# A change to a kernel

A Trainium2 kernel in raw Bass. Each change is traced through the code before it is run; then its result is given, and at the end why.

## The inputs

From the reference program:

~~~python
D_MODEL = 1024
BATCH = 1
SEQ = 256
DEPTH = 2
N_MIXERS = 2
N_CONV_LAYERS = (DEPTH + 1) // 2
N_SSD_LAYERS = DEPTH // 2
RMS_EPS = 1e-6
FFN_RESIDUAL_WEIGHT = 0.5
D_FF = 2816
SC_WIDTH = 3
SSD_EXPAND = 2
D_INNER = SSD_EXPAND * D_MODEL
SSD_HEAD_DIM = 64
SSD_HEADS = D_INNER // SSD_HEAD_DIM
SSD_GROUPS = 8
SSD_HPG = SSD_HEADS // SSD_GROUPS
D_STATE = 128
SSD_CONV_WIDTH = 4
SSD_CONV_DIM = D_INNER + 2 * SSD_GROUPS * D_STATE
SSD_IN_DIM = D_INNER + SSD_CONV_DIM + SSD_HEADS
SSD_CHUNK = 128
N_MEM = 256
XA_HEADS = 4
XA_HEAD_DIM = D_MODEL // XA_HEADS
kernel_name = "hybrid_shortconv_ssd_macaron_memxattn"
~~~

The reference program's inputs, by name, type and shape:

~~~text
x: float32 [1, 256, 1024]
mem: float32 [1, 256, 1024]
ffn_norm: float32 [2, 2, 1024]
ffn_w_gate_up: float32 [2, 2, 1024, 5632]
ffn_w_down: float32 [2, 2, 2816, 1024]
mix_norm: float32 [2, 1024]
conv_w_in: float32 [1, 1024, 3072]
conv_kernel: float32 [1, 3, 1024]
conv_w_out: float32 [1, 1024, 1024]
ssd_w_in: float32 [1, 1024, 6176]
ssd_conv_kernel: float32 [1, 4, 4096]
ssd_conv_bias: float32 [1, 4096]
ssd_dt_bias: float32 [1, 32]
ssd_a_log: float32 [1, 32]
ssd_d_skip: float32 [1, 32]
ssd_gate_norm: float32 [1, 2048]
ssd_w_out: float32 [1, 2048, 1024]
xa_norm: float32 [2, 1024]
xa_mem_norm: float32 [2, 1024]
xa_w_q: float32 [2, 1024, 1024]
xa_w_kv: float32 [2, 1024, 2048]
xa_w_o: float32 [2, 1024, 1024]
final_norm: float32 [1024]
~~~

## The kernel

This version passes the check below. Parts that the changes do not touch are left out, as marked.

~~~python
from contextlib import ExitStack
import numpy as np
import concourse.bass as bass
from concourse import mybir
F32 = mybir.dt.float32
F32R = mybir.dt.float32r
ALU = mybir.AluOpType
ACT = mybir.ActivationFunctionType
AX = mybir.AxisListType
P = 128
SEQ = 256
D_MODEL = 1024
KT = D_MODEL // P
D_FF = 2816
FT = D_FF // P
# ... lines 16 to 18 left out
GROUPS = 8
# ... lines 20 to 23 left out
D_INNER = SSD_HEADS * HD
IT = D_INNER // P
GW = D_INNER // GROUPS
EPS = 1e-6
# ... lines 28 to 30 left out
AHEAD = 3
HALF_W = UNIT_W // 2
X_CHUNKS = [(0, 1), (1, 2), (2, 4), (4, 6), (6, 8)]
N_NORMS = 11
C_GAIN = 0
C_EYE = C_GAIN + N_NORMS * KT
C_CONVK = C_EYE + P
C_SSDK = C_CONVK + KT * 3
# ... lines 39 to 45 left out
C_ALL = C_PICK + SSD_HEADS
# ... lines 47 to 66 left out
def trunk(nc, x_t, mem_t, small, w_gu, w_down, w_conv_in, w_conv_out, w_z, w_xbc, w_dt, w_ssd_out,
# ... lines 68 to 72 left out
    with ExitStack() as ctx:
        def sb(name, shape, dt=F32):
            return ctx.enter_context(nc.sbuf_tensor(name, shape, dt))
# ... lines 76 to 86 left out
        a_hi, a_lo, a_lo_at = a[:, 0], a[:, 1], a_hi_at + 4 * FT * SEQ
# ... lines 88 to 112 left out
        cst = sb("cst", [P, C_ALL])
        ones = sb("ones", [P, P])
# ... lines 115 to 120 left out
        acc = [sb(f"acc{i}", [P, SEQ]) for i in range(2)]
# ... lines 122 to 128 left out
        b_nat = [f32_at(f"b_nat{i}", P, at_ + 4 * UNIT_W) for i, at_ in enumerate((w_hi_at[0], w_lo_at[0]))]
        state = f32_at("state", GW, w_hi_at[2] + 4 * UNIT_W)
        xn = sb("xn", [P, 2, GW])
        xd = sb("xd", [P, 2, GW])
        normed = [t[:, i] for t in (t1_all, t2_all, gate_all, xd) for i in range(2)]
        y_off, xs = t1
# ... lines 135 to 143 stand in the diff
            c0 = UNIT_W + SEQ + i % 2 * 2 * H
            d[n] = raw[:, i // 2, c0:c0 + 2 * H].rearrange("p (c h) -> p c h", c=2)
        a_exp, e_acum, dsd, rest = (sb(n, [P, H]) for n in ("a_exp", "e_acum", "dsd", "rest"))
        da = corr[1][:, :].rearrange("p (c h) -> p c h", c=2)
        tri = cst[:, C_TRI:C_TRI + P]
        bank = [ctx.enter_context(nc.psum_tensor(f"bank{i}", [P, 512], F32)) for i in range(8)]
        mem_in, gain_in, cst_in = sem("mem_in"), sem("gain_in"), sem("cst_in")
        x_in = {k0: sem(f"x_in{k0}") for k0, _ in X_CHUNKS}
# ... lines 152 to 155 left out
        unit_done = sem("unit_done")
        evac = [sem(f"evac{b}") for b in range(4)]
# ... lines 158 to 160 left out
        x_ready = sem("x_ready")
        hhi_ready, h_ready = sem("hhi_ready"), sem("h_ready")
        sq_ready, ssq_step, mem_step = sem("sq_ready"), sem("ssq_step"), sem("mem_step")
# ... lines 164 to 182 left out
        yoff_ready, ysum_ready, rmsy_ready = sem("yoff_ready"), sem("ysum_ready"), sem("rmsy_ready")
        y_done, yo_done, zs_ready, y_ready, ysq_ready, yn_ready = (
            sem(n) for n in ("y_done", "yo_done", "zs_ready", "y_ready", "ysq_ready", "yn_ready"))
# ... lines 186 to 188 left out
        def at_least(eng, s, value):
            if isinstance(value, int) and value <= 0:
                return
            eng.wait_ge(s, value)
# ... lines 193 to 196 left out
        def bank_use(phase, t, banks=4):
# ... lines 198 to 205 left out
                pair_count += KT if name in X_COUNT else units
            if name == "down2":
                pair_first["dt"] = pair_count
                pair_count += 1
# ... lines 210 to 215 stand in the diff
            b, use = bank_use(phase, k)
            return evac[b], use + 1
        FINAL_BANKS = ((2, 3), (5, 6))
        H_FIRST = [KT * b for b in range(LAST_NORM)]
        H_NORMED = 8
        PAIRS = GROUPS * HPG // 2
        DECAY_BANKS = (5, 6, 4, 7)
        def decays_by(s):
# ... lines 224 to 230 stand in the diff
                  "yoff": 12, "square": 13, "root": 14, "yn": 15, "yt": 16, "a_rest": 17}
        due = {}
        for stage, after in STEADY.items():
            for g in range(GROUPS):
                due[stage, TAIL.get(stage, {}).get(g, 4 * g + after)] = g
        block = ctx.enter_context(nc.Block())
        @block.sync
        def _(sp):
            def load(n, src, i=0):
                at_least(sp, lo_ready, n - SLOTS + 1 + SLOTS * i)
                sp.dma_start(raw[:, n % SLOTS, 0:width[n]], src).then_inc(landed[n % SLOTS], 16)
            def load_x(k0, k1):
# ... lines 243 to 255 stand in the diff
                for n in range(SLOTS, 3 * SLOTS):
                    load(n, w[n])
                    if n >= 2 * SLOTS:
                        k0 = 2 * (n - 2 * SLOTS)
                        sp.dma_start(mem[:, k0:k0 + 2, :], mem_t[:, k0:k0 + 2, :]).then_inc(mem_in, 16)
                sp.dma_start(cst[:, C_CONVK:C_ALL], small[:, C_CONVK:C_ALL]).then_inc(cst_in, 16)
# ... lines 262 to 277 left out
            for name, units, _ in PHASES:
# ... lines 279 to 284 left out
                if name == "ssd_out":
                    sp.dma_start(mem[:, :, :], mem_t).then_inc(mem_in, 16)
            for c in range(2):
                cols = slice(c * 512, c * 512 + 512)
                sp.wait_ge(out_ready, c + 1)
                sp.dma_start(out_t[:, 0, cols], final[:, 0, cols]).then_inc(out_landed, 16)
                if c == 0:
                    sp.wait_ge(out_ready_act, 1)
                    sp.dma_start(out_t[:, 1, cols], final[:, 1, cols]).then_inc(out_landed, 16)
            sp.wait_ge(out_landed, 16 * 4)
        @block.scalar
        def _(act):
            def copy(out, in_, scale=1.0):
                return nc.scalar.activation(out, in_, ACT.Copy, scale=scale)
            def split(n, i=0):
                if n >= n_units:
                    return
                s = n % SLOTS
                act.wait_ge(landed[s], 16 * (n // SLOTS + 1) + 16 * i)
                at_least(act, unit_done, n - SLOTS + 1 + SLOTS * i)
                copy(w_hi[s][:, 0:width[n]], raw[:, s, 0:width[n]]).then_inc(hi_ready, 1)
            def norm(b):
                act.wait_ge(spread_done, SS_INDEX[b] + 1)
                spread = bank[4][:, 0:SEQ]
                if b == "mem":
                    copy(rms_mem[:, :], spread).then_inc(rms_ready, 1)
                elif b in (2, 6):
                    copy(rms_k[:, :], spread, HEAD_W ** -0.5).then_inc(rms_ready, 1)
                elif b == NORM_MIX0:
                    nc.scalar.activation(rms_k[:, :], spread, ACT.Square)
                    copy(rms[:, :], spread).then_inc(rms_ready, 1)
                elif b == NORM_MIX1:
                    copy(rms[:, :], spread).then_inc(rms_ready, 1)
                else:
                    copy(rms_k[:, :], spread, 0.5)
                    copy(rms[:, :], spread).then_inc(rms_ready, 1)
            def square(b, k):
                at_least(act, ssq_step, ADDS * b + (max(k - 3, 1) if k >= 3 else 0))
                if k == 1:
                    at_least(act, ss_done, SS_INDEX[b])
                nc.scalar.activation(sq[k % 3][:, :], x[:, k, :], ACT.Square).then_inc(sq_ready, 1)
            def new_h(b, k):
                copy(h_hi[:, k, :], x[:, k, :], gain(b, k)).then_inc(hhi_ready, 1)
            def a_part(j, count, src, signal, i=None):
                act.wait_ge(*signal)
                copy(a_hi[:, j, :], src).then_inc(ahi_ready, 1)
            def corr_copy(b, k, n, i=0):
                act.wait_ge(unit_done, n + 1 + 4 * i)
                copy(corr[k % 2][:, :], bank[b][:, SEQ:]).then_inc(corr_ready, 1)
            def ffn_post(f, u, s, i, out):
                q = s // 2
                act.wait_ge(t_ready, 2 * FT * f + u + 1 + 4 * i)
                if s % 2 == 0:
                    nc.scalar.activation(gate[q][:, :], t1[q][:, :], ACT.Silu).then_inc(silu_ready, 1)
                else:
                    copy(out, t2[q][:, :]).then_inc(ahi_ready, 1)
            def ffn(f):
                n0 = first[f"gu{f}"]
# ... lines 343 to 361 stand in the diff
                    corr_copy(1, 1, n0 + 1)
                    split(n0 + 1 + AHEAD)
                    norm({1: 3, 2: 4, 3: 7}[f])
                    ffn_post(f, 0, 0, 0, None)
                    corr_copy(2, 2, n0 + 2)
                    split(n0 + 2 + AHEAD)
                    ffn_post(f, 1, 1, 0, a_hi[:, 0, :])
# ... lines 369 to 375 stand in the diff
                        ffn_post(f, s - 1, (s - 1) % 4, i, a_hi[:, bass.ds(j, 1), :].rearrange("p a n -> p (a n)"))
                        split(n0 + s + AHEAD, i)
                for s in range(4):
                    u = 4 * (turns - 1) + s
                    corr_copy(s, u, n0 + u)
                    ffn_post(f, u - 1, (s - 1) % 4, 0, a_hi[:, (u - 1) // 2, :])
# ... lines 382 to 384 left out
            def project_out(phase, per_tile):
                n0 = first[phase]
                for k in range(KT):
                    for u in range(per_tile):
                        split(n0 + per_tile * k + u + AHEAD)
# ... lines 390 to 396 stand in the diff
                    act.wait_ge(*x_signal(phase, k))
                    if b <= 7:
                        new_h(b, k)
                    square(b, k)
                    if b == NORM_FINAL:
                        copy(mem[:, k, :], x[:, k, :], gain(b, k)).then_inc(scaled, 1)
            def conv():
                n0 = first["conv_in"]
                for t in range(3 * KT):
# ... lines 406 to 408 left out
                    if t % 3 == 2:
                        b, use = bank_use("conv_in", t)
                        act.wait_ge(evac[b], use + 1)
                        copy(a_hi[:, t // 3, :], t2[t // 3 % 2][:, :]).then_inc(ahi_ready, 1)
                project_out("conv_out", 1)
            def attention(layer):
                n0 = first[f"q{layer}"]
                for s in range(24):
# ... lines 417 to 424 left out
                    for h in range(HEADS):
                        if s == 11 + 2 * h:
                            act.wait_ge(max_ready, HEADS * layer + h + 1)
                            for tt in range(2):
                                nc.scalar.activation(probs[h][:, tt, :], bank[5][:, tt * 256:tt * 256 + 256], ACT.Exp,
                                                     bias=neg_mx[:, tt:tt + 1], accum_out=tot[:, tt:tt + 1]).then_inc(exp_ready, 1)
                        if s == 19 + 2 * h:
                            o_part(layer, h)
                    if s < KT:
                        if s + 2 < KT:
                            new_mem(layer, s + 2)
                        b, use = bank_use(f"q{layer}", s)
                        act.wait_ge(evac[b], use + 1)
                        copy(a_hi[:, KT + s, :], t2[s % 2][:, :]).then_inc(ahi_ready, 1)
                    elif s < 2 * KT:
                        b, use = bank_use(f"k{layer}", s - KT)
                        act.wait_ge(evac[b], use + 1)
                        copy(k_hi[:, s - KT, :], gate[s % 2][:, :]).then_inc(kv_hi, 1)
                    elif s % 2:
                        act.wait_ge(unit_done, n0 + s + 1)
                        c = (s - 2 * KT) // 2
                        for mt in range(2):
                            copy(v_hi[:, mt, c * 256:c * 256 + 256], bank[2 * (c % 2) + mt][:, 0:256],
                                 rms_mem_n[:, mt:mt + 1]).then_inc(kv_hi, 1)
# ... lines 449 to 459 left out
            def o_part(layer, h):
                act.wait_ge(o_done, HEADS * layer + h + 1)
                copy(a_hi[:, 2 * h:2 * h + 2, :], bank[7][:, 0:512].rearrange("p (a n) -> p a n", a=2)).then_inc(ohi_ready, 1)
# ... lines 463 to 467 left out
            def evict_z(c):
                act.wait_ge(unit_done, first["z"] + 4 * c + 4)
                for tt in range(2):
                    b = 2 * (c % 2) + tt
                    copy(z[:, tt, c * 512:c * 512 + 512], bank[b][:, :], rms_n[:, tt:tt + 1]).then_inc(evac[b], 1)
            def normed_hi(k):
                act.wait_ge(normed_ready, k + 1)
                copy(a_hi[:, H_NORMED + k, :], normed[k]).then_inc(nhi_ready, 1)
            def ssd():
# ... lines 477 to 480 left out
                for s in range(16):
                    split(nz + s + AHEAD)
                    if s == 2:
                        norm(NORM_MIX1)
                        act.wait_ge(dt_x, 1)
                        nc.scalar.activation(d["e"][:, :, :], d["abs"][:, :, :], ACT.Exp, scale=-1.0).then_inc(dt_e, 1)
                        nc.scalar.activation(a_exp[:, :], cst[:, C_ALOG:C_ALOG + H], ACT.Exp).then_inc(dt_e, 1)
# ... lines 488 to 491 left out
                    if s == 4:
# ... lines 493 to 495 left out
                        copy(rows[0:2 * H, :], acc[0][0:2 * H, :]).then_inc(row_lo, 1)
                        nc.scalar.activation(e_acum[:, :], d["nacum"][:, 1, :], ACT.Exp, scale=-1.0).then_inc(acum_exp, 1)
# ... lines 498 to 507 left out
                for t in range(SSD_STEPS):
# ... lines 509 to 511 left out
                    if ("a_rest", t) in due:
                        g = due["a_rest", t]
                        act.wait_ge(yt_done, g + 1)
                        for u in range(2):
                            j = 2 * g + u
                            copy(a_hi[:, j, :], bank[5][:, u * SEQ:u * SEQ + SEQ], col(C_GATE, j)).then_inc(yhi_ready, 1)
                    if G < GROUPS:
                        act.wait_ge(unit_done, nx + t + 1)
                        at_least(act, xbc_ready, t - 1)
                        nc.scalar.activation(acc[t % 2][:, :], bank[q][:, 0:SEQ], ACT.Identity, bias=col(C_SSDB, t),
                                             scale=col(C_SSDK, 4 * t + 3)).then_inc(conv_begun, 1)
                    if 0 < t <= 4 * GROUPS:
                        silu_xbc(*divmod(t - 1, 4))
                    if ("state", t) in due:
# ... lines 526 to 528 left out
                        copy(state, bank[4][:, 0:GW]).then_inc(st_ready, 1)
# ... lines 530 to 550 left out
                    if ("zs", t) in due:
                        g = due["zs", t]
                        at_least(act, y_ready, g)
                        nc.scalar.activation(zs[:, :, :], z[:, :, g * GW:g * GW + GW], ACT.Silu).then_inc(zs_ready, 1)
# ... lines 555 to 566 stand in the diff
                    new_h(OUT_NORM["ssd_out"], k)
                    square(OUT_NORM["ssd_out"], k)
            def silu_xbc(G, q):
                b, use = bank_use("xbc", q)
                act.wait_ge(evac[b], use + G + 1)
                if q == 0:
                    at_least(act, cb_done, 2 * G)
                elif q == 1:
                    at_least(act, yo_done, G - 2)
                else:
# ... lines 577 to 582 stand in the diff
            nc.scalar.dma_start(raw[:, 0, HALF_W:UNIT_W], w_gu[0][0][:, HALF_W:UNIT_W]).then_inc(landed[0], 16)
            def half_split(n, part):
                if part == 0:
                    act.wait_ge(half_in[n], 16)
# ... lines 587 to 590 left out
            act.wait_ge(gain_in, 16)
            for k in range(KT):
                if k in x_in:
                    act.wait_ge(x_in[k], 16)
                new_h(0, k)
                if k in (0, 1):
                    half_split(0, k)
                if k in (3, 5):
                    half_split(1, (k - 3) // 2)
            split(2)
# ... lines 601 to 608 stand in the diff
            copy(pick[:, :], cst[:, C_PICK:C_PICK + SSD_HEADS]).then_inc(consts, 1)
            attention(0)
            ffn(1)
            ffn(2)
# ... lines 613 to 617 left out
            for c in range(2):
                cols = slice(c * 512, c * 512 + 512)
                copy(final[:, 1, cols], bank[FINAL_BANKS[1][c]][:, :], rms_n[:, 1:2]).then_inc(out_ready_act, 1)
# ... lines 621 to 623 left out
        def _(dve):
            chain = [0]
            def step(ins):
                chain[0] += 1
                ins.then_inc(dve_step, 1)
                dve.wait_ge(dve_step, chain[0])
            def tt(out, a, b, op=ALU.mult):
                return nc.vector.tensor_tensor(out, a, b, op)
# ... lines 632 to 635 left out
            def split(n, i=0):
                if n >= n_units:
                    return
                s = n % SLOTS
                dve.wait_ge(hi_ready, n + 1 + SLOTS * i)
                rest_of(w_lo[s][:, 0:width[n]], raw[:, s, 0:width[n]], w_hi[s][:, 0:width[n]]).then_inc(lo_ready, 1)
# ... lines 642 to 644 left out
            def inverse_root(r, v, sums, w, share):
                i32 = mybir.dt.int32
                step(nc.vector.tensor_scalar(v, sums, share, EPS, ALU.mult, ALU.add))
                step(nc.vector.tensor_scalar(r.bitcast(i32), v.bitcast(i32), -0.5, float(0x5f3759df), ALU.mult, ALU.add))
                for i in range(3):
                    step(stt(w, r, -0.5, v))
                    step(tt(w, w, r))
                    ins = stt(r, w, 1.5, r, op0=ALU.add)
                    if i < 2:
                        step(ins)
                return ins
            def norm(b, out=None):
                dve.wait_ge(ss_done, SS_INDEX[b] + 1)
                inverse_root((rms_n if out is None else out)[:, :], var_n[:, :], bank[4][:, 256:260].rearrange("p (a b) -> p a b", a=2)[:, :, 0],
                             root_n[:, :], 1.0 / D_MODEL).then_inc(rms_n_ready, 1)
            def ffn_sum(f, u, s, i, j):
                q = s // 2
                b, use = bank_use(f"gu{f}", u)
                dve.wait_ge(corr_ready, pair_first[f"gu{f}"] + u + 1 + 4 * i)
                if s % 2 == 0:
                    at_least(dve, silu_ready, FT * f + j - 1)
                else:
                    at_least(dve, a_ready, FFN_A[f] + j - 1)
                out = t1[q] if s % 2 == 0 else t2[q]
                tt(out[:, :], bank[b][:, 0:SEQ], corr[s % 2][:, :], ALU.add).then_inc(evac[b], 1)
            def ffn_mult(f, u, s, i, j):
                q = s // 2
                b, use = bank_use(f"gu{f}", u)
                dve.wait_ge(evac[b], use + 1 + i)
                if s % 2 == 0:
                    tt(t1[q][:, :], t1[q][:, :], rms[:, :]).then_inc(t_ready, 1)
                else:
                    dve.wait_ge(silu_ready, FT * f + j + 1)
                    tt(t2[q][:, :], t2[q][:, :], gate[q][:, :]).then_inc(t_ready, 1)
            def ffn_unit(f, u, s, i, j):
                ffn_sum(f, u, s, i, j)
                ffn_mult(f, u, s, i, j)
                split(first[f"gu{f}"] + u + AHEAD, i)
            def ffn(f):
                n0 = first[f"gu{f}"]
# ... lines 685 to 704 stand in the diff
                    ffn_mult(f, 0, 0, 0, 0)
                    ffn_sum(f, 2, 2, 0, 1)
                    ffn_mult(f, 1, 1, 0, 0)
# ... lines 708 to 714 stand in the diff
                    ffn_unit(f, 4 * (turns - 1) + s, s, 0, 2 * (turns - 1) + s // 2)
                if f == 0:
                    norm("mem", rms_mem_n)
                project_out(f"down{f}", 2, 2, rms_k)
            def project_out(phase, per_tile, banks, scale):
                n0 = first[phase]
                for k in range(KT):
# ... lines 722 to 728 stand in the diff
                        step(tt(acc[k % 2][:, :], acc[k % 2][:, :], scale[:, :]))
                        tt(x[:, k, :], x[:, k, :], acc[k % 2][:, :], ALU.add).then_inc(x_ready, 1)
                    elif scale is not None:
                        dve.wait_ge(unit_done, n0 + k + 1)
                        tt(acc[k % 2][:, :], bank[b][:, 0:SEQ], scale[:, :]).then_inc(evac[b], 1)
                        dve.wait_ge(evac[b], use + 1)
                        tt(x[:, k, :], x[:, k, :], acc[k % 2][:, :], ALU.add).then_inc(x_ready, 1)
                    else:
                        dve.wait_ge(unit_done, n0 + k + 1)
                        tt(x[:, k, :], bank[b][:, 0:SEQ], x[:, k, :], ALU.add).then_inc(evac[b], 1)
# ... lines 739 to 744 left out
            def conv():
                n0 = first["conv_in"]
                for t in range(3 * KT):
# ... lines 748 to 753 left out
                    b, use = bank_use("conv_in", t)
                    dve.wait_ge(unit_done, n0 + t + 1)
                    if q == 0:
                        tt(t1[0][:, :], bank[b][:, 0:SEQ], rms_k[:, :]).then_inc(evac[b], 1)
                        if t:
                            split(n0 + t + AHEAD)
                        dve.wait_ge(evac[b], use + 1)
                    elif q == 1:
                        tt(padded[:, 2:2 + SEQ], bank[b][:, 0:SEQ], t1[0][:, :]).then_inc(evac[b], 1)
                        if t > 1:
                            split(n0 + t + AHEAD)
                        dve.wait_ge(evac[b], use + 1)
# ... lines 766 to 768 left out
                    else:
                        at_least(dve, a_ready, CONV_A + j - 1)
                        tt(t2[j % 2][:, :], bank[b][:, 0:SEQ], acc[0][:, :]).then_inc(evac[b], 1)
                        split(n0 + t + AHEAD)
                project_out("conv_out", 1, 4, rms)
            def softmax_max(layer, h):
# ... lines 775 to 778 left out
                nc.vector.tensor_scalar(neg_mx[:, :], mx[:, :], -1.0, None, ALU.mult).then_inc(max_ready, 1)
            def softmax_norm(layer, h):
                dve.wait_ge(exp_ready, 2 * (HEADS * layer + h) + 2)
                step(nc.vector.reciprocal(inv_tot[:, :], tot[:, :]))
                for t in range(2):
                    nc.vector.tensor_scalar(probs[h][:, t, :], probs[h][:, t, :], inv_tot[:, t:t + 1], None,
                                            ALU.mult).then_inc(probs_ready, 1)
# ... lines 786 to 788 left out
            def o_part(layer, h):
                dve.wait_ge(ohi_ready, HEADS * layer + h + 1)
                rest_of(a_lo[:, 2 * h:2 * h + 2, :], bank[7][:, :].rearrange("p (a n) -> p a n", a=2),
                        a_hi[:, 2 * h:2 * h + 2, :]).then_inc(o_ready, 1)
            def attention(layer):
                n0 = first[f"q{layer}"]
                for s in range(24):
# ... lines 796 to 807 left out
                    if s < KT:
                        dve.wait_ge(unit_done, n0 + s + 1)
                        b, use = bank_use(f"q{layer}", s)
                        at_least(dve, a_ready, Q_A[layer] + s - 1)
                        tt(t2[s % 2][:, :], bank[b][:, 0:SEQ], rms_k[:, :]).then_inc(evac[b], 1)
# ... lines 813 to 855 left out
            def dt_chain():
                dve.wait_ge(dt_e, 2)
                nc.vector.tensor_scalar(d["u"][:, :, :], d["e"][:, :, :], 1.0, None, ALU.add).then_inc(dt_u, 1)
# ... lines 859 to 869 left out
            def acum_chain():
                dve.wait_ge(acum_done, 1)
                nc.vector.tensor_scalar(d["nacum"][:, :, :], bank[7][:, 256:256 + 2 * H].rearrange("p (c h) -> p c h", c=2),
                                        -1.0, None, ALU.mult).then_inc(acum_ready, 1)
                dve.wait_ge(acum_ready, 1)
                tt(rest[:, :], bank[7][:, 256 + 2 * H:256 + 3 * H], d["nacum"][:, 0, :], ALU.add).then_inc(acum_ready, 1)
                dve.wait_ge(row_hi, 1)
                rest_of(acc[0][:, :], bank[7][:, 0:SEQ], rows[:, :]).then_inc(row_rest, 1)
                dve.wait_ge(row_lo, 1)
                rest_of(rows[H:2 * H, :], acc[0][H:2 * H, :], rows[H:2 * H, :]).then_inc(rows_ready, 1)
# ... lines 880 to 889 left out
            def ssd():
# ... lines 891 to 893 left out
                tt(acc[1][:, :], bank[7][:, 0:SEQ], corr[0][:, :], ALU.add).then_inc(dt_sum, 1)
# ... lines 895 to 918 left out
                for t in range(SSD_STEPS):
                    G, q = divmod(t, 4)
                    if ("a_rest", t) in due:
                        g = due["a_rest", t]
                        dve.wait_ge(yhi_ready, 2 * g + 2)
                        for u in range(2):
                            j = 2 * g + u
                            stt(a_lo[:, j, :], bank[5][:, u * SEQ:u * SEQ + SEQ], col(C_GATE, j),
                                a_hi[:, j, :].bitcast(F32), op1=ALU.subtract).then_inc(yt_ready, 1)
                    if ("yoff", t) in due:
# ... lines 929 to 933 left out
                        if g >= LATE:
                            dve.wait_ge(yoff_ready, g + 1)
                            dve.wait_ge(y_added, g + 1)
                            tt(y[g % 2][:, 1, :], y[g % 2][:, 1, :], y_off, ALU.add).then_inc(ysum_ready, 1)
                            dve.wait_ge(ysum_ready, g + 1)
                            dve.wait_ge(zs_ready, g + 1)
# ... lines 940 to 954 stand in the diff
                        o = acc[t % 2]
                        for w in range(3):
                            late = 3 - w
                            ins = stt(o[:, late:SEQ], bank[q][:, 0:SEQ - late], col(C_SSDK, 4 * t + w), o[:, late:SEQ], op1=ALU.add)
                            if w < 2:
                                step(ins)
                            else:
                                ins.then_inc(evac[q], 1)
                    if t < SSD_UNITS and q == 3:
                        split(nx + t + AHEAD)
                    if ("y_add", t) in due:
# ... lines 966 to 969 left out
                        tt(y[g % 2][:, :, :], bank[7][:, :].rearrange("p (a n) -> p a n", a=2), xd[:, :, :], ALU.add).then_inc(y_added, 1)
# ... lines 971 to 990 left out
                for k in range(KT):
                    dve.wait_ge(unit_done, nx + SSD_UNITS + k + 1)
                    b, use = bank_use("ssd_out", k)
                    tt(x[:, k, :], bank[b][:, k // 4 * SEQ:k // 4 * SEQ + SEQ], x[:, k, :], ALU.add).then_inc(evac[b], 1)
                    split(nx + SSD_UNITS + k + AHEAD)
                    new_h(OUT_NORM["ssd_out"], k)
            nc.vector.memset(ones[:, :], 1.0).then_inc(ones_set, 1)
# ... lines 998 to 1005 left out
            dve.wait_ge(gain_in, 16)
            for k in range(KT):
                if k in x_in:
                    dve.wait_ge(x_in[k], 16)
# ... lines 1010 to 1027 left out
            for c in range(2):
                cols = slice(c * 512, c * 512 + 512)
                nc.vector.tensor_scalar(final[:, 0, cols], bank[FINAL_BANKS[0][c]][:, :], rms_n[:, 0:1], None, ALU.mult).then_inc(out_ready, 1)
        @block.gpsimd
        def _(pool):
            steps = [0]
            chain = [0]
            def add_squares(b):
                for k in range(1, KT - 1):
                    pool.wait_ge(sq_ready, KT * b + k + 1)
# ... lines 1038 to 1040 left out
                    nc.gpsimd.tensor_tensor(ssq[:, :], first_term[:, :], sq[k % 3][:, :], ALU.add).then_inc(ssq_step, 1)
            def mem_square(i):
                pool.wait_ge(mem_step, 2 * i)
                src = mem[:, bass.ds(i - 1, 1), :].rearrange("p a n -> p (a n)")
                nc.gpsimd.tensor_tensor(mem_sq[:, :], src, src, ALU.mult).then_inc(mem_step, 1)
                pool.wait_ge(mem_step, 2 * i + 1)
                nc.gpsimd.tensor_tensor(mem_ssq[:, :], mem_ssq[:, :], mem_sq[:, :], ALU.add).then_inc(mem_step, 1)
            def a_part(j, count, src):
                pool.wait_ge(ahi_ready, count + 1)
                nc.gpsimd.tensor_tensor(j(a_lo), src, j(a_hi).bitcast(F32), ALU.subtract).then_inc(a_ready, 1)
# ... lines 1051 to 1064 left out
                project_out(f"down{f}")
            def project_out(phase):
                add_squares(OUT_NORM[phase])
            def attention(layer):
# ... lines 1069 to 1082 stand in the diff
                    step(nc.gpsimd.tensor_tensor(w, w, r, ALU.mult))
                    step(nc.gpsimd.tensor_scalar(w, w, -0.5, 1.5, ALU.mult, ALU.add))
                    step(nc.gpsimd.tensor_tensor(r, w, r, ALU.mult), rmsy_ready if i == 2 else pool_step)
            def ssd():
                for k in range(KT):
                    pool.wait_ge(nhi_ready, k + 1)
                    nc.gpsimd.tensor_tensor(a_lo[:, H_NORMED + k, :], normed[k], a_hi[:, H_NORMED + k, :].bitcast(F32), ALU.subtract).then_inc(nh_ready, 1)
                for t in range(SSD_STEPS):
                    if ("yoff", t) in due:
                        g = due["yoff", t]
                        if g >= LATE:
                            continue
                        pool.wait_ge(yoff_ready, g + 1)
                        pool.wait_ge(y_added, g + 1)
                        nc.gpsimd.tensor_tensor(y[g % 2][:, 1, :], y[g % 2][:, 1, :], y_off, ALU.add).then_inc(ysum_ready, 1)
# ... lines 1098 to 1108 stand in the diff
            for k in range(KT):
                a_part(lambda t, k=k: t[:, k, :], CONV_A + k, t2[k % 2][:, :])
            project_out("conv_out")
            attention(0)
# ... lines 1113 to 1118 left out
        def _(pe):
            def mm(out, lhs, rhs, start, stop, check=False):
                return nc.tensor.matmul(out, lhs, rhs, start=start, stop=stop, skip_group_check=check)
# ... lines 1122 to 1133 left out
            def half(out, k):
                return out[:, k // 4 * SEQ:k // 4 * SEQ + SEQ]
            def unit(n, out, blocks, k0, r, start, stop, i=0, ready=None, check=False, part=None):
# ... lines 1137 to 1144 left out
                if k == blocks - 1:
                    ins.then_inc(unit_done, 1)
            def pair_unit(n, out, blocks, k0, r, start, stop, i=0, ready=None, part=None):
# ... lines 1148 to 1151 left out
                if ks[-1] == blocks - 1:
                    ins.then_inc(unit_done, 1)
            def half_units():
                for t, part in ((0, range(4)), (1, range(4)), (0, range(4, 6)), (1, range(4, 6)), (0, range(6, KT)), (1, range(6, KT))):
# ... lines 1156 to 1160 left out
                    if part[-1] == KT - 1:
                        ins.then_inc(unit_done, 1)
            def opening(one_unit, name, b):
# ... lines 1164 to 1181 left out
                one_unit(first[name] + 3, free(name, 3), KT, 0, h, True, True)
            def norm_sums(b):
                at_least(pe, rms_ready, SS_INDEX[b])
                if b == "mem":
                    pe.wait_ge(mem_step, 2 * KT + 2)
# ... lines 1187 to 1197 stand in the diff
                source = rms_mem_n if b == "mem" else rms_n
                for t in range(2):
                    ins = nc.tensor.transpose(bank[4][:, t * P:t * P + P], source[:, t:t + 1].broadcast_to((P, P)), cst[:, C_EYE:C_EYE + P])
                ins.then_inc(spread_done, 1)
            def free(phase, t, banks=4, i=0):
                b, use = bank_use(phase, t, banks)
                at_least(pe, evac[b], use + i)
                return bank[b]
            def ffn(f):
# ... lines 1207 to 1214 left out
                half = FT // 2
                def pair(i, ready):
                    for t in range(2):
                        out = free(name, t, 2, i)
                        for u in range(2):
                            pair_unit(n0 + 2 * t + u, out, half, u * half, a, u == 0, u == 1, i, ready if t == 0 else None)
                if f == 0:
                    norm_sums("mem")
# ... lines 1223 to 1230 stand in the diff
                    unit(first[name] + t, free(name, t), KT, 0, h, True, True)
            def scores(h):
                for t in range(2):
                    for k in range(2):
                        lq = slice(t * P, t * P + P)
# ... lines 1236 to 1255 left out
            def natural_unit(n, outs, k0, l_hi, l_lo, start, stop, ready=None):
# ... lines 1257 to 1266 left out
                ins.then_inc(unit_done, 1)
# ... lines 1268 to 1300 left out
            def output_tile(layer, t, k0, k1):
# ... lines 1302 to 1311 left out
                if k1 == KT:
                    ins.then_inc(unit_done, 1)
            def wait_v(layer, h):
                for mt in range(2):
                    vb, use = bank_use(f"v{layer}", 2 * h + mt)
# ... lines 1317 to 1347 left out
            def ssd():
# ... lines 1349 to 1352 left out
                for s in range(16):
# ... lines 1354 to 1369 left out
                    if s == 3:
# ... lines 1371 to 1374 left out
                        mm(bank[7][:, 256 + 2 * H:256 + 3 * H], ones[:, :], da[:, 0, 0:H], True, True).then_inc(acum_done, 1)
# ... lines 1376 to 1379 left out
                for t in range(SSD_STEPS):
# ... lines 1381 to 1393 left out
                    if 0 <= g < GROUPS and q == 0:
# ... lines 1395 to 1403 left out
                        nc.tensor.transpose(bank[6][:, 256:384], act_xbc[0][:, 0:P], cst[:, C_EYE:C_EYE + P]).then_inc(cb_done, 1)
                    if t == SSD_UNITS:
                        second_halves(range(1), range(KT - 2))
                    if ("yt", t) in due:
                        g = due["yt", t]
                        pe.wait_ge(yn_ready, 2 * g + 2)
# ... lines 1410 to 1417 left out
                    if ("y", t) in due:
# ... lines 1419 to 1423 left out
                        mm(bank[4][:, 0:GW], b_nat[g % 2], xs, True, True).then_inc(state_done, 1)
# ... lines 1425 to 1432 left out
                    if ("yo", t) in due:
                        g = due["yo", t]
                        pe.wait_ge(st_ready, g + 1)
                        mm(bank[4][:, 256:512], c_t[g % 3][:, P:2 * P], state, True, True).then_inc(yo_done, 1)
                    g = G - 1
                    if 0 <= g < GROUPS and q == 1:
                        pe.wait_ge(xbc_ready, 4 * g + 4)
                        at_least(pe, yt_ready, 2 * (g - 2))
                        for c in range(2):
                            for u in range(2):
                                ins = nc.tensor.transpose(bank[5][:, c * 256 + u * P:c * 256 + u * P + P],
                                                          act_xbc[2 + u][:, c * P:c * P + P], cst[:, C_EYE:C_EYE + P])
                        ins.then_inc(xt_done, 1)
                second_halves(range(1, 3), range(KT - 2))
# ... lines 1447 to 1453 stand in the diff
            project("conv_in", NORM_MIX0, 3 * KT)
            for t in range(KT):
                unit(first["conv_out"] + t, free("conv_out", t), KT, 0, a, True, True,
                     ready=(a_ready, CONV_A) if t == 0 else None)
# ... lines 1458 to 1469 left out
            for b in FINAL_BANKS[0]:
                pe.wait_ge(evac[b], uses["down3"][b])
# ... lines 1472 to 1492 left out
def kernel(**inputs):
# ... lines 1494 to 1501 left out
    ones = np.ones((P, P), np.float32)
# ... lines 1503 to 1505 left out
    small = np.concatenate([
# ... lines 1507 to 1538 left out
~~~

## The check

Each version is built for the chip and then run in the instruction-level simulator with its race detector on. The run must end, and the outputs must be finite and agree with the reference within bounds. A version can fail by a data race, a semaphore race, a deadlock, NaN or inf, wrong values, a read of memory that it has not written, or a refusal by the build. The simulator fills memory that was never written with NaN and refuses most reads of bytes that still belong to an earlier tile. The race detector takes semaphore waits and drains, with what follows from them, as order. Queue order serves between TensorE's matmuls and transposes, except in the row-tile case below; on another engine it does not order a compute instruction's write after an earlier compute instruction's read, whatever the distance. It also counts as data races, when nothing orders them, two engines on one PSUM bank and 32-partition quadrant, reads included; two matmuls from different row tiles of one tiling mode into one bank and quadrant; and two Pool instructions in which different Q7 cores both read or both write the same 16 partitions, the cores being counted from each operand's start partition. A wait on an engine's compute instruction covers its earlier compute instructions. Most reads of SBUF or PSUM bytes last written under another tensor's name are refused, padding included.

## Change 1, to the kernel above

~~~diff
--- before.py
+++ after.py
@@ -135,9 +135,9 @@
         y = [t2_all, sb("y1", [P, 2, GW])]
         sq_y, zs = sq[2], gate_all
         mem_sq, mem_ssq = acc
-        var_y, rms_y = sb("var_y", [P, 2]), sb("rms_y", [P, 2])
-        rms_n, rms_mem_n, var_n, root_n, sum_y, root_y = (
-            sb(n, [P, 2]) for n in ("rms_n", "rms_mem_n", "var_n", "root_n", "sum_y", "root_y"))
+        var_y, rms_y, sum_y = (sb(n, [P, 2, 2]) for n in ("var_y", "rms_y", "sum_y"))
+        rms_n, rms_mem_n, var_n, root_n = (sb(n, [P, 2]) for n in ("rms_n", "rms_mem_n", "var_n", "root_n"))
+        root_y = sb("root_y", [P, 2, 2])
         H = SSD_HEADS
         d = {n: sb("dt_" + n, [P, 2, H]) for n in ("sp", "nacum")}
         for i, n in enumerate(("x", "abs", "e", "u", "ln", "c", "inv")):
@@ -210,6 +210,7 @@
         OUT_NORM = {"down0": 1, "conv_out": 2, "o0": 3, "down1": 4, "down2": 5, "ssd_out": 6, "o1": 7, "down3": 8}
         SS_INDEX = {0: 0, "mem": 1, 1: 2, 2: 3, 3: 4, 4: 5, 5: 6, 6: 7, 7: 8, 8: 9}
         ADDS = KT - 2
+        LAST_TILE = ("down3", KT - 1)
         def x_signal(phase, k):
             if phase in X_COUNT:
                 return x_ready, X_COUNT[phase] + k + 1
@@ -224,7 +225,7 @@
             return 0 if s < 5 else min(PAIRS, s - 4 if s < 12 else 2 * s - 15)
         SSD_UNITS = 4 * GROUPS + KT
         SSD_STEPS = SSD_UNITS + 2
-        LATE = 5
+        LATE, LAST_ROOT = 5, 7
         TAIL = {"y": {7: 35}, "zs": {7: 36}, "state": {7: 36}, "y_add": {7: 36}, "yo": {6: 34, 7: 36}, "yoff": {6: 35, 7: 37},
                 "square": {6: 36, 7: 38}, "root": {6: 37, 7: 38}, "yn": {5: 34, 6: 37, 7: 38}, "yt": {5: 35, 6: 38, 7: 39}, "a_rest": {5: 36, 6: 39, 7: 40}}
         STEADY = {"cb": 4, "xt": 5, "b_nat": 5, "m0": 5, "m1": 6, "xn": 6, "y": 9, "zs": 9, "state": 10, "y_add": 10, "yo": 11,
@@ -243,13 +244,13 @@
                 sp.dma_start(x[:, k0:k1, :], x_t[:, k0:k1, :]).then_inc(x_in[k0], 16)
             def load_start(w):
                 load_x(0, 1)
-                sp.dma_start(cst[:, 0:C_EYE], small[:, 0:C_EYE]).then_inc(gain_in, 16)
                 load_x(1, 2)
                 load_x(2, 4)
                 sp.dma_start(raw[:, 1, 0:HALF_W], w[1][:, 0:HALF_W]).then_inc(half_in[1], 16)
                 load_x(4, 6)
                 load_x(6, 8)
                 sp.dma_start(raw[:, 1, HALF_W:UNIT_W], w[1][:, HALF_W:UNIT_W]).then_inc(landed[1], 16)
+                sp.wait_ge(x_in[2], 16)
                 for n in range(2, SLOTS):
                     load(n, w[n])
                 sp.dma_start(cst[:, C_EYE:C_CONVK], small[:, C_EYE:C_CONVK]).then_inc(eye_in, 16)
@@ -343,19 +344,29 @@
                 turns = FT // 2
                 if f == 0:
                     corr_copy(0, 0, n0)
+                    square(0, 4)
+                    split(4)
+                    square(0, 5)
                     corr_copy(1, 1, n0 + 1)
-                    split(n0 + 1 + AHEAD)
+                    square(0, 6)
+                    split(5)
+                    square(0, 7)
                     act.wait_ge(evac[0], 1)
                     corr_copy(2, 2, n0 + 2)
-                    split(n0 + 2 + AHEAD)
+                    split(6)
                     act.wait_ge(evac[1], 1)
                     corr_copy(3, 3, n0 + 3)
                     nc.scalar.activation(tot[:, 0:1], ones[:, 0:1], ACT.Silu)
-                    split(n0 + 3 + AHEAD)
                     norm(0)
+                    split(7)
                     ffn_post(f, 0, 0, 0, None)
                     ffn_post(f, 1, 1, 0, a_hi[:, 0, :])
                     ffn_post(f, 2, 2, 0, None)
+                    for u in range(4, 8):
+                        corr_copy(u % 4, u, n0 + u)
+                        ffn_post(f, u - 1, (u - 1) % 4, 0, a_hi[:, (u - 1) // 2, :])
+                        if u > 4:
+                            split(u + AHEAD)
                 else:
                     split(n0 + AHEAD)
                     corr_copy(0, 0, n0)
@@ -369,7 +380,7 @@
                     corr_copy(3, 3, n0 + 3)
                     ffn_post(f, 2, 2, 0, None)
                     split(n0 + 3 + AHEAD)
-                with act.Fori(1, turns - 1) as i:
+                with act.Fori(1 if f else 2, turns - 1) as i:
                     for s in range(4):
                         corr_copy(s, s, n0 + s, i)
                         j = 2 * i + (s - 1) // 2
@@ -390,7 +401,7 @@
                     if phase == "down0" and k == 1:
                         norm("mem")
                     b = OUT_NORM[phase]
-                    if per_tile == 2:
+                    if per_tile == 2 and (phase, k) != LAST_TILE:
                         corr_copy(k % 2, k, n0 + 2 * k + 1)
                     if phase[0] == "o" and k == 0:
                         nc.scalar.activation(tot[:, 0:1], ones[:, 0:1], ACT.Silu)
@@ -555,12 +566,12 @@
                     if ("square", t) in due:
                         g = due["square", t]
                         act.wait_ge(y_ready, g + 1)
-                        at_least(act, rmsy_ready, g)
+                        at_least(act, rmsy_ready, g - 1)
                         for c in range(2):
                             if g or c:
                                 act.wait_ge(ysq_ready, 2 * g + c)
                             nc.scalar.activation(sq_y[:, :], y[g % 2][:, c, :], ACT.Square,
-                                                 accum_out=sum_y[:, c:c + 1]).then_inc(ysq_ready, 1)
+                                                 accum_out=sum_y[:, g % 2, c:c + 1]).then_inc(ysq_ready, 1)
                 for k in range(KT):
                     split(nx + SSD_UNITS + k + AHEAD)
                     act.wait_ge(*x_signal("ssd_out", k))
@@ -577,6 +588,7 @@
                     at_least(act, xt_done, G)
                 out = c_t[G % 3] if q == 1 else act_xbc[q]
                 nc.scalar.activation(out, acc[q % 2][:, :], ACT.Silu).then_inc(xbc_ready, 1)
+            nc.scalar.dma_start(cst[:, 0:C_EYE], small[:, 0:C_EYE]).then_inc(gain_in, 16)
             nc.scalar.dma_start(raw[:, 0, 0:HALF_W], w_gu[0][0][:, 0:HALF_W]).then_inc(half_in[0], 16)
             act.wait_ge(ones_set, 1)
             copy(corr[0][:, 0:P], ones[:, :])
@@ -601,8 +613,7 @@
             for k in range(3):
                 square(0, k)
             split(3)
-            for k in range(3, KT):
-                square(0, k)
+            square(0, 3)
             ffn(0)
             conv()
             act.wait_ge(cst_in, 16)
@@ -685,20 +696,25 @@
                 turns = FT // 2
                 split(n0 + AHEAD)
                 ffn_sum(f, 0, 0, 0, 0)
-                ffn_sum(f, 1, 1, 0, 0)
                 if f == 0:
-                    split(n0 + 1 + AHEAD)
+                    split(4)
+                    ffn_sum(f, 1, 1, 0, 0)
+                    split(5)
                     ffn_sum(f, 2, 2, 0, 1)
-                    split(n0 + 2 + AHEAD)
+                    norm(0)
+                    split(6)
                     ffn_sum(f, 3, 3, 0, 1)
-                    norm(0)
-                    split(n0 + 3 + AHEAD)
+                    split(7)
                     dve.wait_ge(rms_ready, SS_INDEX[0] + 1)
-                    ffn_mult(f, 0, 0, 0, 0)
-                    ffn_mult(f, 1, 1, 0, 0)
-                    ffn_mult(f, 2, 2, 0, 1)
-                    ffn_mult(f, 3, 3, 0, 1)
+                    for u in range(4):
+                        ffn_mult(f, u, u, 0, u // 2)
+                    for u in range(4, 8):
+                        ffn_sum(f, u, u % 4, 0, u // 2)
+                        ffn_mult(f, u, u % 4, 0, u // 2)
+                        if u > 4:
+                            split(u + AHEAD)
                 else:
+                    ffn_sum(f, 1, 1, 0, 0)
                     norm({1: 3, 2: 4, 3: 7}[f])
                     split(n0 + 1 + AHEAD)
                     dve.wait_ge(rms_ready, SS_INDEX[{1: 3, 2: 4, 3: 7}[f]] + 1)
@@ -708,7 +724,7 @@
                     split(n0 + 2 + AHEAD)
                     ffn_mult(f, 2, 2, 0, 1)
                     ffn_unit(f, 3, 3, 0, 1)
-                with dve.Fori(1, turns - 1) as i:
+                with dve.Fori(1 if f else 2, turns - 1) as i:
                     for s in range(4):
                         ffn_unit(f, s, s, i, 2 * i + s // 2)
                 for s in range(4):
@@ -722,7 +738,12 @@
                     if per_tile == 2:
                         split(n0 + 2 * k + AHEAD)
                     b, use = bank_use(phase, k, banks)
-                    if per_tile == 2:
+                    if (phase, k) == LAST_TILE:
+                        dve.wait_ge(unit_done, n0 + 2 * k + 2)
+                        tt(acc[k % 2][:, :], bank[b][:, 0:SEQ], scale[:, :]).then_inc(evac[b], 1)
+                        dve.wait_ge(evac[b], use + 1)
+                        tt(x[:, k, :], x[:, k, :], acc[k % 2][:, :], ALU.add).then_inc(x_ready, 1)
+                    elif per_tile == 2:
                         dve.wait_ge(corr_ready, pair_first[phase] + k + 1)
                         tt(acc[k % 2][:, :], bank[b][:, 0:SEQ], corr[k % 2][:, :], ALU.add).then_inc(evac[b], 1)
                         dve.wait_ge(evac[b], use + 1)
@@ -940,15 +961,15 @@
                             tt(y[g % 2][:, :, :], y[g % 2][:, :, :], zs[:, :, :]).then_inc(y_ready, 1)
                     if t < SSD_UNITS and q != 3:
                         split(nx + t + AHEAD)
-                    if ("root", t) in due and due["root", t] >= LATE:
+                    if ("root", t) in due and due["root", t] >= LAST_ROOT:
                         g = due["root", t]
                         dve.wait_ge(ysq_ready, 2 * g + 2)
-                        inverse_root(rms_y[:, :], var_y[:, :], sum_y[:, :], root_y[:, :], 1.0 / GW).then_inc(rmsy_ready, 1)
+                        inverse_root(rms_y[:, g % 2, :], var_y[:, g % 2, :], sum_y[:, g % 2, :], root_y[:, g % 2, :], 1.0 / GW).then_inc(rmsy_ready, 1)
                     if ("yn", t) in due:
                         g = due["yn", t]
                         dve.wait_ge(rmsy_ready, g + 1)
                         for c in range(2):
-                            nc.vector.tensor_scalar(y[g % 2][:, c, :], y[g % 2][:, c, :], rms_y[:, c:c + 1], None,
+                            nc.vector.tensor_scalar(y[g % 2][:, c, :], y[g % 2][:, c, :], rms_y[:, g % 2, c:c + 1], None,
                                                     ALU.mult).then_inc(yn_ready, 1)
                     if G < GROUPS:
                         dve.wait_ge(conv_begun, t + 1)
@@ -1069,14 +1090,14 @@
                 for k in range(KT):
                     a_part(lambda t, k=k: t[:, KT + k, :], Q_A[layer] + k, t2[k % 2][:, :])
                 project_out(f"o{layer}")
-            def inverse_root_y():
+            def inverse_root_y(g):
                 def step(ins, done=pool_step):
                     ins.then_inc(done, 1)
                     if done is pool_step:
                         chain[0] += 1
                         pool.wait_ge(pool_step, chain[0])
-                r, v, w = rms_y[:, :], var_y[:, :], root_y[:, :]
-                step(nc.gpsimd.tensor_scalar(v, sum_y[:, :], 1.0 / GW, EPS, ALU.mult, ALU.add))
+                r, v, w = (t[:, g % 2, :] for t in (rms_y, var_y, root_y))
+                step(nc.gpsimd.tensor_scalar(v, sum_y[:, g % 2, :], 1.0 / GW, EPS, ALU.mult, ALU.add))
                 step(nc.gpsimd.tensor_scalar(r.bitcast(mybir.dt.int32), v.bitcast(mybir.dt.int32), -0.5, float(0x5f3759df), ALU.mult, ALU.add))
                 for i in range(3):
                     step(nc.gpsimd.tensor_tensor(w, v, r, ALU.mult))
@@ -1098,11 +1119,11 @@
                         pool.wait_ge(ysum_ready, g + 1)
                         pool.wait_ge(zs_ready, g + 1)
                         nc.gpsimd.tensor_tensor(y[g % 2][:, :, :], y[g % 2][:, :, :], zs[:, :, :], ALU.mult).then_inc(y_ready, 1)
-                    if ("root", t) in due and due["root", t] < LATE:
+                    if ("root", t) in due and due["root", t] < LAST_ROOT:
                         g = due["root", t]
                         pool.wait_ge(ysq_ready, 2 * g + 2)
-                        at_least(pool, yn_ready, 2 * g)
-                        inverse_root_y()
+                        at_least(pool, yn_ready, 2 * (g - 1))
+                        inverse_root_y(g)
                 project_out("ssd_out")
             add_squares(0)
             ffn(0)
@@ -1187,11 +1208,13 @@
                     terms = [mem_ssq]
                 else:
                     pe.wait_ge(ssq_step, ADDS * (b + 1))
-                    pe.wait_ge(sq_ready, KT * (b + 1))
                     terms = [ssq, sq[(KT - 1) % 3]]
-                for t in range(2):
-                    for i, term in enumerate(terms):
-                        ins = mm(bank[4][:, 256 + 2 * t:258 + 2 * t], term[:, t * P:t * P + P], ones[:, 0:2], i == 0, i == len(terms) - 1)
+                for i, term in enumerate(terms):
+                    if i == 1:
+                        pe.wait_ge(sq_ready, KT * (b + 1))
+                    for t in range(2):
+                        ins = mm(bank[4][:, 256 + 2 * t:258 + 2 * t], term[:, t * P:t * P + P], ones[:, 0:2],
+                                 i == 0, i == len(terms) - 1, check=True)
                 ins.then_inc(ss_done, 1)
             def norm_spread(b):
                 pe.wait_ge(rms_n_ready, SS_INDEX[b] + 1)
@@ -1223,8 +1246,14 @@
                 pair(0, (a_ready, FFN_A[f]))
                 if f == 0:
                     norm_spread("mem")
-                with pe.Fori(1, KT // 2) as i:
+                with pe.Fori(1, KT // 2 if f < 3 else KT // 2 - 1) as i:
                     pair(i, None)
+                if f == 3:
+                    for t in range(KT - 2, KT):
+                        out = free(name, t, 2)
+                        for u in range(2):
+                            one_unit = pair_unit if t == KT - 2 else unit
+                            one_unit(n0 + 2 * t + u, out, half, u * half, a, u == 0, u == 1)
             def project(name, b, tiles=KT, extra=None):
                 opening(unit, name, b)
                 for t in range(4, tiles):
@@ -1447,7 +1476,7 @@
                 second_halves(range(3), range(KT - 2, KT))
                 second_halves(range(3, KT), range(KT))
             pe.wait_ge(ones_set, 1)
-            for i in range(5):
+            for i in range(11):
                 mm(bank[7][:, 0:SEQ], ones[:, :], ones[:, 0:1].broadcast_to((P, SEQ)), True, True)
             ffn(0)
             project_conv = first["conv_in"]
~~~

### Trace

1. The hunks, in order.
- Lines 135-143: `var_y`, `rms_y`, `sum_y`, `root_y` become [P, 2, 2], indexed by g % 2.
- Line 210: new `LAST_TILE = ("down3", 7)`.
- Line 224: `LATE, LAST_ROOT = 5, 7`.
- Line 243: the gain load leaves SP, which now also waits on `x_in[2]`. The load is issued from ScalarE (line 577), still on `gain_in`.
- Lines 343-380 and 601: ScalarE does squares 4-7 inside `ffn(0)`. Units 4-7 are unrolled and the loop starts at 2.
- Line 390: no `corr_copy` for the last tile.
- Line 555: the square waits `rmsy_ready` >= g - 1 and writes `sum_y[:, g % 2]`.
- Lines 685-708: the VectorE twin of the `ffn(0)` unrolling, with `norm(0)` earlier.
- Line 722: VectorE takes the last tile straight from PSUM.
- Line 940: VectorE does roots only for g >= 7, with parity indices.
- Lines 1069 and 1098: Pool does roots for g < 7, waiting `yn_ready` >= 2(g - 1).
- Line 1187: `norm_sums` puts the term loop outside the half loop, with `check=True`, in bank 4 columns 256-259.
- Line 1223: PE loops two pairs for f == 3, then handles tiles 6 and 7 apart, the last with `unit`.
- Line 1447: 11 warm-up matmuls instead of 5.

2. Startup. Who writes the gain before `new_h(0, k)`? The ScalarE-queue DMA increments `gain_in` by 16. ScalarE and VectorE both keep `wait_ge(gain_in, 16)`. `x_in` has keys 0, 1, 2, 4, 6, so `x_in[2]` exists, and SP has already issued that load. This closes.

3. Squares 4-7. `square(0, 4)` waits `ssq_step` >= max(1, 1) = 1 and overwrites `sq[1]`. Pool's k = 1 addition needs `sq_ready` 2, met before `ffn(0)`. `square(0, 7)` waits for 4 and needs Pool's k = 4 addition, which needs `sq_ready` 5. No cycle is visible there. ScalarE reaches square 7 after `corr_copy(1, 1, n0 + 1)`, so PE must finish two units before `norm_sums(0)` waits for all squares. The place inside `opening` is in left-out lines, so this is not decided here.

4. Unrolled units 4-7. In the old loop i = 1 called `split(3 + s, 1)`, that is units 7, 8, 9, 10. The new code splits 7 beforehand and then u + 3 for u = 5, 6, 7, that is 8, 9, 10. The count agrees. `corr_copy` for u = 4 overwrites `corr[0]`, last read by `ffn_sum` of unit 2. ScalarE has just passed `ffn_post(f, 2, 2, 0, None)`, which waits `t_ready` 3, issued by VectorE after that sum. For u = 5, `corr[1]` was read by sum 3, and `ffn_post` of unit 3 waits `t_ready` 4 first. `Fori(2, 10)` then starts at unit 8. This closes.

5. Last tile. PE for f == 3 covers t = 0, 1, then i = 1, 2 covers t = 2..5, then 6 and 7. ScalarE omits only (down3, 7), and VectorE's branch for it waits `unit_done` n0 + 16, both units of the tile. Bank 1 gets one `evac` as before. `acc[1]` was last read by the x addition of k = 5; the `step` of k = 6 comes after it and is waited for. The operands, one PSUM and one SBUF, are legal on VectorE.

6. `norm_sums` for b != "mem". The order is now:
- i = 0, t = 0: start True, columns 256-257.
- i = 0, t = 1: start True, columns 258-259.
- i = 1, t = 0: start False.
- i = 1, t = 1: start False.

Do the two open groups disturb each other? Each matmul has M = 128, so each covers all four quadrants of bank 4. The Trainium skill's PSUM page states that a first matmul clears the written-bits over the whole 2 KiB bank in the quadrants it writes, and that a later matmul without it overwrites where the bit is clear. The start at t = 1 clears the bits of columns 256-257. The second matmul of t = 0 then replaces the `ssq` term with the last square's term alone. `skip_group_check` lets it through. Tokens 0-127 get a sum over one tile of eight, so their inverse root is roughly 2.8 times too large. This is a finite, wrong value, comparable only at the end of the run.

7. SSD parity buffers. `square` g writes `sum_y[:, g % 2]`, last read by root g - 2. After it `rmsy_ready` is g - 1, which is the wait. Root g rewrites `rms_y[:, g % 2]`, read by yn of g - 2; that yn brings `yn_ready` to 2(g - 1), also the wait. Root 7 on VectorE reuses buffers of Pool's root 5; VectorE waited `rmsy_ready` 6 at yn 5. The ordering is right where the roots are issued.

8. Are all roots issued? Times from STEADY and TAIL:
- Root g is at 4g + 14 for g <= 5: 14, 18, 22, 26, 30, 34. TAIL gives root 6 at 37 and root 7 at 38.
- yoff g is at 4g + 12 for g <= 5: 12, 16, 20, 24, 28, 32. TAIL gives yoff 6 at 35 and yoff 7 at 37.

Pool's loop body begins `if ("yoff", t) in due:`, takes g, and then has `if g >= LATE:` with `continue`. That `continue` leaves the whole body for this t, including the root block below it.
- First trips, t = 14 and t = 18: no yoff due, and roots 0 and 1 run.
- Middle trip, t = 32: yoff 5 continues; no root is due.
- t = 34: no yoff, and root 5 runs, since 5 < 7.
- t = 35: yoff 6 continues; no root is due.
- t = 37: yoff 7 is due, 7 >= 5, `continue`. Root 6 is due at the same t and is skipped.

Could VectorE cover it? Its condition is `due["root", t] >= LAST_ROOT`, and 6 >= 7 is false. Before the change VectorE did every root from 5 up, so the `continue` cost nothing.

9. Consequence. `rmsy_ready` receives one increment for each of roots 0-5 and stands at 6. At t = 37 VectorE meets yn with g = 6 and executes `dve.wait_ge(rmsy_ready, g + 1)`, that is >= 7. The only other increment is root 7, which VectorE issues at t = 38, behind this wait in its own stream. The wait can never be met. PE then waits at yt 6 for `yn_ready` 14, and ssd_out stalls.

10. Ranking. The interleaved groups of step 6 corrupt values from norm 0 onward, but finite values do not stop the run, and the comparison needs outputs. The missing root of steps 8 and 9 is certain on every schedule and stops the run in the SSD layer, before any output. The five extra warm-up matmuls repeat an existing operation. The forecast is a hang at VectorE's wait for `rmsy_ready` 7, with the wrong norm sums hidden behind it.

Verdict before the run: it deadlocks (chance of passing: 2 in 100).

### Result

The version deadlocked.

~~~text
DeadlockException: Deadlock detected!
simulate(): machine quiescent with 22 timeline(s) still parked — deadlock:
  core 0 I-11525: parked on SemWait { wait: SyncWait { sync_type: semaphore, id: 201, ant_name: Some("yn_ready"), wait_mode: sem_ge_imm, wait_value: Some(14), wait_reg: None }, receive_overhead_ns: 12 }
  core 0 I-13437: parked on SemWait { wait: SyncWait { sync_type: semaphore, id: 118, ant_name: Some("lo_ready"), wait_mode: sem_ge_reg, wait_value: None, wait_reg: Some("SP_tmp_720") }, receive_overhead_ns: 0 }
  core 0 I-2760: parked on SemWait { wait: SyncWait { sync_type: semaphore, id: 202, ant_name: Some("yt_done"), wait_mode: sem_ge_imm, wait_value: Some(7), wait_reg: None }, receive_overhead_ns: 8 }
  core 0 I-5273: parked on SemWait { wait: SyncWait { sync_type: semaphore, id: 195, ant_name: Some("rmsy_ready"), wait_mode: sem_ge_imm, wait_value: Some(7), wait_reg: None }, receive_overhead_ns: 7 }
[cut]
~~~

## Trying a fix

Steps 8 and 9 found this: the parked `rmsy_ready` 7 is VectorE's yn 6, and `yn_ready` 14 and `yt_done` 7 follow. Pool's yoff condition must exclude late groups without `continue`. Step 6's second start in `norm_sums` is mended too, keeping the early `ssq` terms.

~~~diff
--- before.py
+++ after.py
@@ -1110,8 +1110,6 @@
                     nc.gpsimd.tensor_tensor(a_lo[:, H_NORMED + k, :], normed[k], a_hi[:, H_NORMED + k, :].bitcast(F32), ALU.subtract).then_inc(nh_ready, 1)
                 for t in range(SSD_STEPS):
-                    if ("yoff", t) in due:
+                    if ("yoff", t) in due and due["yoff", t] < LATE:
                         g = due["yoff", t]
-                        if g >= LATE:
-                            continue
                         pool.wait_ge(yoff_ready, g + 1)
                         pool.wait_ge(y_added, g + 1)
@@ -1215,5 +1213,5 @@
                     for t in range(2):
                         ins = mm(bank[4][:, 256 + 2 * t:258 + 2 * t], term[:, t * P:t * P + P], ones[:, 0:2],
-                                 i == 0, i == len(terms) - 1, check=True)
+                                 i == 0 and t == 0, i == len(terms) - 1, check=True)
                 ins.then_inc(ss_done, 1)
             def norm_spread(b):
~~~

Pool now issues root 6 at t = 37, so `rmsy_ready` reaches 7 and yn 6 proceeds. Root 7 then follows on VectorE. In `norm_sums` the single start clears bank 4's written-bits; the first matmul of columns 258-259 overwrites and both second terms add. For "mem" both single terms overwrite. The main risk is a race or wrong value hidden in parts the first run never reached, such as the last tile. Chance of passing: 85 in 100.

The patched version passed the check.

The run confirms that both hunks together pass the check; the patched version was not run on a chip. Neither hunk was run alone, so the `norm_sums` one is not proven by itself. The patch cures the fault and gives up nothing of the change. "Pool's yoff condition must exclude late groups" is too strong: moving Pool's root block above the `yoff` block would also issue root 6.

## Why change 1 failed

A `continue` in an unrolled Python loop drops every later block of that trip, and a count that is never issued cannot be waited for. This comes from the code itself. Before the change VectorE issued every root from `LATE` up, so the `continue` had nothing to skip. A chip running these streams would hang too (not run), since no instruction supplies the missing increment.

The hidden fault of step 6 rests on the PSUM rule that it cites. Before the change the loop finished one column pair before it started the other.

The trace in hindsight. The forecast was right, by the real cause. Steps 8 and 9 decided it.

One step is false. Step 10 says "The five extra warm-up matmuls"; `range(5)` became `range(11)`, so there are six. Nothing hangs on it.

Step 3 left the place of `norm_sums(0)` open because `opening` is left out; the printed parked waits for `yn_ready`, `yt_done` and `rmsy_ready` are in the SSD part, so the run got past it. Step 6's fault was hidden by the hang and not run alone. The patched version does not have it: `i == 0 and t == 0` clears the bank's bits once, so both column pairs overwrite first and then add, as the Trainium skill's PSUM page describes.

To carry over. When a threshold moves work from one engine to another in a statically unrolled schedule, list every t at which the new owner has two stages due, and check that no `continue` for one stage skips the other.
